# A change to a kernel

A Trainium2 kernel in raw Bass. Each change is traced through the code before it is run; then its result is given, and at the end why.

## The inputs

From the reference program:

~~~python
D_MODEL = 1024
BATCH = 1
SEQ = 256
DEPTH = 1
HEAD_DIM = 64
DA_HEADS = 4
DA_QK = DA_HEADS * 2 * HEAD_DIM
DA_V = DA_HEADS * 2 * HEAD_DIM
NA_HEADS = 8
NA_W = NA_HEADS * HEAD_DIM
GRID_W = 64
NA_ROWS = 8
NA_COLS = 16
Q_BLOCK = 128
D_FF = int(math.ceil(8 * D_MODEL / 3 / 256) * 256)
IN_COLS = 2 * DA_QK + DA_V + 3 * NA_W + 2 * D_MODEL
EPS = 1e-6
NEG = -1e30
MLA_HEADS = 8
MLA_NOPE_DIM = 64
MLA_ROPE_DIM = 32
MLA_QK_DIM = MLA_NOPE_DIM + MLA_ROPE_DIM
MLA_V_DIM = 64
MLA_WIDTH = MLA_HEADS * MLA_V_DIM
MLA_Q_RANK = 384
MLA_KV_RANK = 256
ROPE_THETA = 10000.0
GLA_HEADS = 4
GLA_DV = D_MODEL // 2
GLA_DK = GLA_DV // 2
GLA_HEAD_K = GLA_DK // GLA_HEADS
GLA_HEAD_V = GLA_DV // GLA_HEADS
GLA_GATE_RANK = 16
GLA_GATE_TAU = 16.0
GLA_CHUNK = 64
D_FF_2 = -(-8 * D_MODEL // (3 * 256)) * 256
NORM_EPS = 1e-6
IN_SIZES = (MLA_Q_RANK, MLA_KV_RANK, MLA_ROPE_DIM,
            GLA_DK, GLA_DK, GLA_DV, GLA_GATE_RANK, GLA_DV,
            D_MODEL, D_MODEL)
def setup_inputs(seed=0):
    out = dict(first_inputs(seed))
    for name, value in second_inputs(seed + 1).items():
        if name != "x":
            out[name + "_2"] = value
    return out
def setup_inputs(seed=0):
    import zlib
    import numpy as np
    out = dict(_drawn_inputs(seed))
    spreads = {}
    factors = {'subln_w': 3.056,
     'rpb': 2.714,
     'post_mix_w': 2.982,
     'pre_ffn_w': 3.124,
     'post_ffn_w': 4.538,
     'ln_mix_2': 6.456,
     'mla_norm_cq_2': 8.0,
     'mla_norm_ckv_2': 8.0,
     'gla_b_gate_2': 6.942,
     'gla_norm_2': 8.0,
     'ln_ffn_2': 16.566,
     'final_norm_2': 8.075}
    for name, (base, spread) in spreads.items():
        noise = np.random.default_rng([zlib.crc32(name.encode()), seed]).standard_normal(out[name].shape)
        drawn = base * np.exp(spread * noise) if base else spread * noise
        out[name] = __import__('jax').numpy.asarray(drawn.astype(out[name].dtype))
    for name, factor in factors.items():
        out[name] = (out[name] * factor).astype(out[name].dtype)
    return out
~~~

## The kernel

This version passes the check below. Parts that the changes do not touch are left out, as marked.

~~~python
import math
from contextlib import ExitStack
import concourse.bass as bass
from concourse import mybir
F32 = mybir.dt.float32
F32R = mybir.dt.float32r
BF16 = mybir.dt.bfloat16
I32 = mybir.dt.int32
U32 = mybir.dt.uint32
ALU = mybir.AluOpType
ACT = mybir.ActivationFunctionType
AX = mybir.AxisListType
P = 128
SEQ = 256
TOKS = SEQ // P
D = 1024
KD = D // P
# ... lines 18 to 22 left out
DA_HEADS, NA_HEADS, HD = 4, 8, 64
# ... lines 24 to 26 left out
MLA_H, NOPE, ROPE, MLA_QK, MLA_V = 8, 64, 32, 96, 64
Q_RANK, KV_RANK = 384, 256
GLA_H, GLA_DK, GLA_DV, GLA_CHUNK = 4, 64, 128, 64
LEVELS = (32, 16, 8, 4, 2, 1)
GAIN_COLS = {"pre_mix_w": (0, 8), "pre_ffn_w": (8, 8), "ln_mix_2": (16, 8), "ln_ffn_2": (24, 8),
# ... lines 32 to 37 stand in the diff
    ("v_a_q_b", ("w_in",), KD, ((0, 1024, 512, 0), (0, 1536, 512, 512))),
    ("k_b_v_b", ("w_in",), KD, ((0, 2048, 512, 0), (0, 2560, 512, 512))),
# ... lines 40 to 62 left out
SC = {s[0]: s for s in SUPER}
# ... lines 64 to 93 left out
    name, kt = UNITS[u]
# ... lines 95 to 97 left out
    name, kt = UNITS[u]
# ... lines 99 to 105 left out
def timeline(last=None):
    out = []
    def do(*step):
        return ("do",) + step
# ... lines 110 to 122 left out
    def run(name, sizes, after={}, halves=False):
        first, n = 0, SC[name][2]
        for size in sizes:
            for t in range(TOKS):
                kts = range(first, first + size)
# ... lines 128 to 145 left out
        after = {(1, 1): [do("ffn_turn", f"{up}5", 1)]}
# ... lines 147 to 167 left out
    for i in range(8):
# ... lines 169 to 175 left out
        q[e + 3] += [do("pv", "da", i), do("da_out", i)]
        if i % 4 == 3:
            q[e + 4].append(do("da_norm", i // 4))
# ... lines 179 to 189 stand in the diff
    mm("k_b_v_b", 4, q[0:8], 1, 2)
    mm("gate_a", 4, q[8:16], 1, 2)
# ... lines 192 to 200 left out
    run("gla_qk", [4, 4], {(0, 0): [do("latent_turn", 0)], (0, 2): [do("gate_lr_turn", 1)],
                           (1, 0): [do("latent_turn", 1)], (1, 2): [do("decay_logits")],
                           (1, 7): [do("decay_sums")]})
# ... lines 204 to 216 stand in the diff
    mm("gla_v_og", 4, g[0:8], 1, 2)
    run("uq", [3])
# ... lines 219 to 221 left out
    m[0] = [do("mla_turn", 0), do("gla_heads", 1)]
    m[1] = [do("mla_turn", 1)]
    m[2] = [do("turn_y", "gla", 0)]
# ... lines 225 to 234 stand in the diff
    run("mla_o", [4], {(1, 2): [do("norm_turn", "merged2", 0)]})
    run("out2", [4, 4], {(0, 2): [do("norm_turn", "merged2", 1)], (1, 5): [do("norm_turn", "ffn2", 0)]})
    ffn("up2", "down2", "ffn2", None)
    return out
def program(nc, known, last, ins, out):
    marks, counts, sems = {}, {}, {}
    steps = timeline(last)
    ctx = ExitStack()
    with ctx:
        def tick(name, key=None, by=1):
            if name not in sems:
                sems[name] = ctx.enter_context(nc.semaphore(name))
            counts[name] = counts.get(name, 0) + by
            marks[name, key] = counts[name]
            return sems[name], by
        def at(name, key=None):
            if name not in sems:
                sems[name] = ctx.enter_context(nc.semaphore(name))
            return sems[name], known.get((name, key), 1) if known else 1
        def last_of(name):
            return sems[name], counts[name]
        def sb(name, shape, dtype=F32, scope=ctx):
# ... lines 257 to 260 left out
        lo = sb("weights_low", [P, RING, 1024], F32R)
        row = sb("row", [P, TOKS, D])
        hT = [sb("h_high", [P, KD, SEQ], F32R), sb("h_low", [P, KD, SEQ], F32R)]
        yT = [sb("y_high", [P, KD, SEQ], F32R), sb("y_low", [P, KD, SEQ], F32R)]
        gain = sb("gain", [P, D])
        ident = sb("ident", [P, P])
# ... lines 267 to 269 left out
        after = sb("sum_after", [P, P])
        lmask = sb("level_mask", [P, 7, GLA_CHUNK])
# ... lines 272 to 283 left out
        def sb1(name, shape, dtype=F32):
# ... lines 285 to 300 left out
        with ExitStack() as s:
            gqk = sb("gla_qk", [P, TOKS, 512], F32, s)
            gv = sb("gla_v", [P, TOKS, 512], F32, s)
            gqT = sb("gla_q_T", [P, 2, SEQ], F32, s)
            gkT = sb("gla_k_T", [P, 2, SEQ], F32, s)
# ... lines 306 to 309 left out
            ED = sb("level_decay", [P, 2, SEQ], F32, s)
            QE = sb("level_decay_2", [P, 2, SEQ], F32, s)
            gz, EDs = QE, (ED, QE, gl)
            AC = sb("gla_attn_parts", [P, 2, 4, GLA_CHUNK], F32, s)
# ... lines 314 to 337 left out
        acc = ctx.enter_context(nc.psum_tensor("acc", [P, 4, 512], F32))
        aux = [ctx.enter_context(nc.psum_tensor(f"aux{i}", [P, 512], F32)) for i in range(4)]
# ... lines 340 to 343 left out
        def stat(key, n=1):
            if key not in cols:
                cols[key] = free_col[0]
                free_col[0] += n
                assert free_col[0] <= 256
            return stats[:, cols[key]:cols[key] + n]
# ... lines 350 to 402 left out
        def att_q(kind, hb, i):
            qt, n = divmod(i, 4)
# ... lines 405 to 408 left out
        def att_k(kind, hb, i):
            qt, n = divmod(i, 4)
# ... lines 411 to 413 left out
        def att_keys(kind, i):
            return (i // 4 + 1) * P if kind == "mla" else SEQ
        bank_of, busy_until = {}, [-1] * 4
# ... lines 417 to 420 left out
        for i, st in enumerate(steps):
            if st[0] != "do":
                continue
            kind, *a = st[1:]
# ... lines 425 to 431 stand in the diff
                for e in range(2):
                    key = (a[0], 2 * a[1] + e)
                    bank_of[key] = min(range(4), key=lambda n: busy_until[n])
# ... lines 435 to 446 left out
        probs = {"da": T1, "na": T1, "mla": T2}
        probs_T = {"da": PT1, "na": PT1, "mla": PT2}
        block = ctx.enter_context(nc.Block())
        @block.sync
        def _(sp):
# ... lines 452 to 459 left out
            def weights(u):
                name = UNITS[u][0]
                slot = u % RING
# ... lines 463 to 466 left out
                for m, kt, c, w, d in loads(u):
                    src = dram[SC[name][1][m]][0, kt * P:(kt + n) * P, c:c + w].rearrange("(j p) c -> p j c", p=P)
                    dst = tile[:, :, d:d + w]
                    if n == 1:
                        dst, src = dst[:, 0, :], src[:, 0, :]
# ... lines 472 to 488 left out
            flat = gates1.rearrange("p g t d -> p (g t d)")
            for r in range(2):
                src = bass.AP(tensor=dram["rpb"].tensor,
# ... lines 492 to 522 left out
        def _(act):
# ... lines 524 to 632 left out
            GAIN = {"ffn": ("down", "post_ffn_w"), "mix2": ("final", "final_norm_2")}
            def step(kind, *a):
# ... lines 635 to 645 left out
                elif kind == "norm_turn":
# ... lines 647 to 652 left out
                    if t == TOKS - 1 and tag in GAIN:
                        key, src = GAIN[tag]
                        src = ins[src]
                        src = src if len(src.shape) == 2 else src.rearrange("(a n) -> a n", a=1)
# ... lines 657 to 675 left out
                elif kind == "score":
                    kind, i = a
                    n = att_keys(kind, i)
                    T = probs[kind]
                    act.wait_ge(*at("logits", (kind, i)))
                    for hb in range(2):
# ... lines 682 to 685 left out
                        j.then_inc(*tick("probs", (kind, i)))
                elif kind == "turn_p":
                    kind, i = a
                    act.wait_ge(*at("turned", ("p", kind, i)))
                    if i >= 2:
                        act.wait_ge(*at("pv_done", (kind, i - 2)))
                    w = {"da": 1, "na": 2, "mla": 2}[kind]
                    n = att_keys(kind, i)
                    nc.scalar.activation(
                        probs_T[kind][:, i % 2, 0:w * 256].rearrange("p (h n) -> p h n", h=w)[:, :, 0:n],
                        aux[bank_of[kind, i]][:, 0:w * 256].rearrange("p (h n) -> p h n", h=w)[:, :, 0:n], ACT.Copy)\
                        .then_inc(*tick("turned_out", ("p", kind, i)))
                elif kind == "da_out":
                    i, = a
                    qt, n = divmod(i, 4)
                    act.wait_ge(*at("pv_done", ("da", i)))
                    nc.scalar.activation(row[:, qt, 512 + n * P:512 + n * P + P], aux[bank_of["da", i]][:, 0:P],
                                         ACT.Copy).then_inc(*tick("act", ("da_out", i)))
                    if i >= 2:
                        act.wait_ge(*at("sumsq", ("da_head", i - 2)))
                    junk = lam_in[:, 2 * (i % 2):2 * (i % 2) + 2, :].rearrange("p a b -> p (a b)")
                    nc.scalar.activation(junk, aux[bank_of["da", i]][:, 0:P], ACT.Square,
                                         accum_out=stat(("ss", ("da", qt)), 4)[:, n:n + 1])\
# ... lines 709 to 714 stand in the diff
                elif kind == "ffn_turn":
                    name, t = a
# ... lines 717 to 724 left out
                elif kind == "gla_qk_turn":
                    t, = a
                    act.wait_ge(*at("turned", ("gla_qk", t)))
# ... lines 728 to 731 left out
                    i.then_inc(*tick("turned_out", ("gla_qk", t)))
                elif kind == "gate_lr_turn":
                    t, = a
                    act.wait_ge(*at("turned", ("lr", t)))
                    nc.scalar.activation(lrT[:, t * P:(t + 1) * P], aux[2 + t][0:16, 0:P], ACT.Copy)\
                        .then_inc(*tick("turned_out", ("lr", t)))
# ... lines 738 to 743 left out
                elif kind == "decay_sums":
                    act.wait_ge(*at("gla_done", "sums"))
# ... lines 746 to 749 left out
                elif kind == "decay_q":
                    act.wait_ge(*at("act", "bT"))
                    act.wait_ge(*at("pool", "attn_zero"))
# ... lines 753 to 759 left out
                elif kind == "gla_decay":
                    n, = a
                    e = EDs[n % 3]
# ... lines 763 to 769 stand in the diff
                            nc.scalar.activation(AT[s, :, :, hb, c, :].rearrange("p t f i -> p (t f) i"),
                                                 AC[s, hb, :, :], ACT.Copy).then_inc(*tick("act", "attn_blocks"))
                elif kind == "gla_output":
                    t, = a
                    act.wait_ge(*at("gla_done", ("out", t)))
# ... lines 775 to 778 left out
                elif kind == "mla_turn":
                    t, = a
                    for b in range(4):
                        act.wait_ge(*at("turned", ("mla", t, b)))
                        dst = (qmT, kmT)[b // 2]
                        nc.scalar.activation(dst[:, 4 * (b % 2):4 * (b % 2) + 4, t * P:(t + 1) * P],
                                             aux[b][0:MLA_QK, :].rearrange("p (k s) -> p k s", k=4), ACT.Copy)\
                            .then_inc(*tick("turned_out", ("mla", t, b)))
            def load_gains(name):
                c, n = GAIN_COLS[name]
                src = ins[name].rearrange("a (n p) -> (a n) p", p=P)
                act.dma_start(grow[c:c + n, :], src).then_inc(
# ... lines 791 to 812 left out
        def _(pe):
            reader = {}
# ... lines 815 to 823 left out
            def fill_zeros(n):
                for _ in range(n):
                    nc.tensor.matmul(aux[2][:, 0:P], row[:, 0, 0:P], row[:, 0, 0:P], start=True, stop=True)
            def into(bank):
                if bank in reader:
                    pe.wait_ge(*at(*reader[bank]))
            def turn(key, bank, tiles, read):
                into(bank)
                for n, src in enumerate(tiles):
                    w = src.shape[-1]
                    i = nc.tensor.transpose(aux[bank][0:w, n * P:(n + 1) * P], src, ident[:, :])
                i.then_inc(*tick("turned", key))
                reader[bank] = read
            def slices(ap, n):
                return [ap[:, k * P:(k + 1) * P] for k in range(n)]
# ... lines 839 to 842 left out
            def product(name, t, kt, half_):
# ... lines 844 to 846 left out
                kts = SC[name][2]
                tag = OPERAND_READY.get(name)
                late_low = None
                if kt == 0:
# ... lines 851 to 857 stand in the diff
                if kt == 4 and tag in NORMED:
                    pe.wait_ge(*at("turned_low", (tag, t, 1)))
                if name in ("down", "down2") and kt % 4 == 0:
                    pe.wait_ge(*at("turned_low", (name.replace("down", "up") + str(kt // 4), t)))
# ... lines 862 to 864 left out
                sl = slice(t * P, (t + 1) * P)
                if late_low and name != "qk_a":
                    passes = ((xh, hi), (xh, lo), (xl, hi))
# ... lines 868 to 874 stand in the diff
                    if late_low and lhs is xl:
                        pe.wait_ge(*at(*late_low))
                    if half_ is not None:
# ... lines 878 to 907 left out
            def step(kind, *a):
                if kind == "norm_turn":
                    tag, t, *part = a
                    src = row if tag.startswith("merged") else x
                    for b in part or range(2):
                        if tag == "mix":
                            pe.wait_ge(*at(f"x_loaded{t}_{b}"))
                        elif tag.startswith("merged"):
# ... lines 916 to 921 stand in the diff
                    into(2)
                    fill(a[0])
# ... lines 924 to 929 left out
                elif kind == "qk_a_turn":
                    t, = a
                    pe.wait_ge(*at("acc_act", ("qk_a", t)))
                    for b, r in ((0, ("vec", ("q_a", t))), (1, ("turned_out", ("k_a", t)))):
                        turn(("qk_a", t, b), 2 * t + b, slices(row[:, t, 512 * b:512 * b + 512], 4), r)
                elif kind in ("q_b_turn", "k_b_turn"):
                    t, = a
                    pe.wait_ge(*at("acc_act", ("v_a_q_b" if kind == "q_b_turn" else "k_b_v_b", t)))
                    turn((kind[:3], t), bank_of[kind[:3], t], slices(row[:, t, 0:512], 4),
                         ("turned_out", (kind[:3], t)))
                elif kind == "pair":
                    kind, j = a
                    if j == 0:
                        if kind == "da":
                            pe.wait_ge(*at("vec", ("q_a", 1)))
                            pe.wait_ge(*at("turned_out", ("k_a", 1)))
# ... lines 946 to 959 left out
                elif kind == "score":
# ... lines 961 to 963 left out
                    if i == 0:
                        pe.wait_ge(*at("turned_out", ("mla", 1, 3)))
                    bank = bank_of[kind, i]
# ... lines 967 to 972 left out
                    reader[bank] = ("logits", (kind, i))
# ... lines 974 to 980 stand in the diff
                        for kt in range(att_keys(kind, i) // P):
                            m = nc.tensor.transpose(aux[bank][:, hb * 256 + kt * P:hb * 256 + (kt + 1) * P],
                                                    T[:, i % 2, hb * 256 + kt * P:hb * 256 + (kt + 1) * P],
                                                    ident[:, :])
                    m.then_inc(*tick("turned", ("p", kind, i)))
                    reader[bank] = ("turned_out", ("p", kind, i))
                elif kind == "pv":
                    kind, i = a
                    qt, n = divmod(i, 4)
                    pe.wait_ge(*at("turned_out", ("p", kind, i)))
                    if i == 0:
                        v, s = {"da": (va, ("acc_vec", ("v_a_q_b", 1))), "na": (vb, ("acc_vec", ("k_b_v_b", 1))),
                                "mla": (vm, ("acc_vec", ("ukv", 1)))}[kind]
                        pe.wait_ge(*at(*s))
# ... lines 995 to 1010 stand in the diff
                           "na": row[:, t, 512:1024]}[kind]
                    pe.wait_ge(*at("vec", ("y", kind, t)))
                    turn(("y", kind, t), bank_of["y", kind, t], slices(src, 4), ("turned_low", ("y", kind, t)))
# ... lines 1014 to 1024 left out
                elif kind == "gla_qk_turn":
                    t, = a
                    pe.wait_ge(*at("acc_act", ("gla_qk", t)))
# ... lines 1028 to 1032 left out
                elif kind == "decay_logits":
                    into(0)
                    pe.wait_ge(*at("small2_loaded"))
                    pe.wait_ge(*at("turned_out", ("lr", 1)))
# ... lines 1037 to 1039 left out
                    m.then_inc(*tick("gla_done", "logits"))
                    reader[0] = ("vec", "z")
                elif kind == "decay_sums":
# ... lines 1043 to 1052 left out
                        m = nc.tensor.matmul(aux[1][:, t * 256:t * 256 + 256], after[:, :], gl[:, t, :],
                                             start=True, stop=True)
# ... lines 1055 to 1081 stand in the diff
                    into(3)
                    pe.wait_ge(*at("acc_vec", ("gla_v_og", 1)))
                    for c, b, col in ((0, 2, 0), (2, 2, 256), (1, 3, 0)):
# ... lines 1085 to 1090 left out
                    m.then_inc(*tick("gla_done", "state"))
                    reader[2] = reader[3] = ("vec", "states")
                elif kind == "gla_output":
# ... lines 1094 to 1096 left out
                    pe.wait_ge(*at("act", "attn_blocks"))
                    bank = bank_of["out", t]
# ... lines 1099 to 1113 left out
                    m.then_inc(*tick("gla_done", ("out", t)))
                    reader[bank] = ("act", ("gla_sq", t))
                elif kind == "mla_turn":
# ... lines 1117 to 1119 left out
                    pe.wait_ge(*at("acc_act", ("ukv", t)))
                    for b in range(4):
                        src = (row[:, t, 0:768].rearrange("p (h d) -> p h d", h=MLA_H), ktm[:, t, :, :])[b // 2]
# ... lines 1123 to 1129 stand in the diff
            reader[3] = ("gains", 0)
            for st in steps:
                if st == ("do", "norm_turn", "mix", 1, 0):
# ... lines 1133 to 1136 left out
        def _(dve):
# ... lines 1138 to 1160 left out
            def then(i):
                i.then_inc(*tick("vec_chain"))
                dve.wait_ge(*last_of("vec_chain"))
            def signal(i, name, key, wait=False):
                i.then_inc(*tick(name, key))
                if wait:
                    dve.wait_ge(*last_of(name))
            def turned_low(key, bank, n, dst, kt0, t, scale=1.0):
# ... lines 1169 to 1177 left out
            def bcast(ap, n):
                return ap.rearrange("p (k o) -> p k o", o=1).to_broadcast([P, ap.shape[1], n])
            def residual(name, t, c, b):
                src = aux[0][:, 0:256] if b == 2 else acc[:, 2 * t + b, :]
# ... lines 1182 to 1208 left out
                    signal(nc.vector.tensor_scalar(va[:, t, :], a0, scaled("mix", t), None, ALU.mult),
                           "acc_vec", (name, t))
                elif name == "k_b_v_b":
                    signal(nc.vector.tensor_scalar(vb[:, t, :], a1, scaled("mix", t), None, ALU.mult),
                           "acc_vec", (name, t))
# ... lines 1214 to 1219 left out
                    i = nc.vector.scalar_tensor_tensor(two(g), acc_of(t), scaled("mix", t), two(bias),
                                                       ALU.mult, ALU.add)
# ... lines 1222 to 1302 left out
                    signal(nc.vector.tensor_copy(ktm[:, t, :, NOPE:MLA_QK], k), "vec", ("k_rotated", t))
# ... lines 1304 to 1308 left out
            def step(kind, *a):
# ... lines 1310 to 1318 left out
                elif kind == "bias":
# ... lines 1320 to 1323 left out
                    flat = gates1.rearrange("p g t d -> p (g t d)")
# ... lines 1325 to 1328 left out
                    signal(nc.vector.tensor_tensor(nbias[:, :, n, :], far, w, ALU.subtract), "vec", ("bias", n))
                elif kind == "distance":
# ... lines 1331 to 1334 left out
                    signal(nc.vector.tensor_scalar(lam[:, 2:3], lam[:, 2:3], -(0.8 - 0.6), None, ALU.add), "vec",
                           "lambda", True)
                elif kind == "norm_turn":
# ... lines 1338 to 1351 stand in the diff
                elif kind == "gain_turn":
                    dve.wait_ge(*at("gains_turned", 1))
# ... lines 1354 to 1356 left out
                elif kind == "qk_a_turn":
                    t, = a
                    dve.wait_ge(*at("turned", ("qk_a", t, 0)))
# ... lines 1360 to 1362 left out
                elif kind == "score":
                    kind, i = a
                    qt, n = divmod(i, 4)
                    T = probs[kind]
                    keys = att_keys(kind, i)
# ... lines 1368 to 1372 left out
                    if i >= 2:
                        dve.wait_ge(*at("turned", ("p", kind, i - 2)))
                    elif kind == "na":
                        dve.wait_ge(*at("turned", ("p", "da", 6 + i)))
                    for hb in range(2):
                        if kind == "da":
                            add, scale = dist[:, qt, :], 4.0 ** -(n + 1)
                        elif kind == "na":
                            add, scale = nbias[:, 2 * n + hb, 2 - 2 * qt:6 - 2 * qt, :].rearrange(
                                "p t j -> p (t j)"), 1.0
                        else:
                            add, scale = causal[:, SEQ - keys:SEQ], MLA_QK ** -0.5
# ... lines 1385 to 1389 left out
                elif kind == "combine":
                    i, = a
                    T = T1[:, i % 2, :]
                    dve.wait_ge(*at("probs", ("da", i)))
# ... lines 1394 to 1402 left out
                elif kind == "da_heads":
                    qt, = a
                    dve.wait_ge(*at("rstd", ("da", qt)))
                    o = ob1[:, qt, :].rearrange("p (h d) -> p h d", h=4)
# ... lines 1407 to 1424 stand in the diff
                elif kind == "ffn_turn":
                    name, t = a
# ... lines 1427 to 1442 left out
                elif kind == "decay_logits":
                    dve.wait_ge(*at("gla_done", "logits"))
# ... lines 1445 to 1452 left out
                elif kind == "gla_decay":
                    n, = a
                    m = LEVELS[n]
# ... lines 1456 to 1462 stand in the diff
                    nc.vector.tensor_tensor(e[:, :, 0:m], ref, b[:, :, 0:m], ALU.subtract)\
                        .then_inc(*tick("vec", ("level_diff", n)))
                    nc.vector.tensor_tensor(e[:, :, m:2 * m], b[:, :, m:2 * m], ref, ALU.subtract)\
                        .then_inc(*tick("vec", ("level_diff", n)))
# ... lines 1467 to 1472 stand in the diff
                        nc.vector.tensor_tensor(e[:, :, half_], e[:, :, half_], T[:, :, half_], ALU.mult)\
                            .then_inc(*tick("vec", ("level_k", n)))
                elif kind == "decay_k":
                    dve.wait_ge(*at("act", "kdec_exp"))
                    dve.wait_ge(*at("acc_act", ("gla_qk", 1)))
                    signal(nc.vector.tensor_tensor(kdec[:, :, :], kdec[:, :, :], gqk[:, :, 256:512], ALU.mult),
                           "vec", "kdec")
                elif kind == "decay_q":
                    dve.wait_ge(*at("act", "dchunk"))
                    for hb in range(2):
# ... lines 1483 to 1506 stand in the diff
                    then(nc.vector.tensor_copy(ST[:, 0, :, :].rearrange("p f e -> p (f e)"), aux[2][:, 0:256]))
                    for c, b, col in ((1, 3, 0), (2, 2, 256)):
# ... lines 1509 to 1566 left out
        def _(pool):
            g = nc.gpsimd
            def then(i):
                i.then_inc(*tick("pool_chain"))
                pool.wait_ge(*last_of("pool_chain"))
            def done(i, name, key):
                i.then_inc(*tick(name, key))
                pool.wait_ge(*last_of(name))
# ... lines 1575 to 1683 left out
            for t in range(TOKS):
                rstd("sumsq", ("mix", t), D)
            for i, st in enumerate(steps):
                if st == ("do", "latent_turn", 0):
# ... lines 1688 to 1695 stand in the diff
                    take_half(*st[1:])
                elif st[0] in ("mm", "ahead"):
                    continue
# ... lines 1699 to 1728 left out
~~~

## The check

Each version is built for the chip and then run in the instruction-level simulator with its race detector on. The run must end, and the outputs must be finite and agree with the reference within bounds. A version can fail by a data race, a semaphore race, a deadlock, NaN or inf, wrong values, a read of memory that it has not written, or a refusal by the build. The simulator fills memory that was never written with NaN and refuses most reads of bytes that still belong to an earlier tile.

## Change 1, to the kernel above

~~~diff
--- before.py
+++ after.py
@@ -32,6 +32,7 @@
              "mla_norm_cq_2": (32, 3), "mla_norm_ckv_2": (35, 2), "subln_w": (37, 1), "gla_norm_2": (38, 1)}
 N_GAIN = 39
 RING = 9
+TILED = ("na", "mla")
 PIECES = (slice(0, 512), slice(512, 768), slice(768, 1024))
 SUPER = [
     ("qk_a", ("w_in",), KD, ((0, 0, 512, 0), (0, 512, 512, 512))),
@@ -179,11 +180,10 @@
             q[e + 5].append(do("da_heads", i // 4))
             q[20 + i // 4].append(do("turn_y", "da", i // 4))
         q[10 + e].append(do("score", "na", i))
+        q[11 + e].append(do("share", "na", i))
         q[12 + e].append(do("turn_p", "na", i))
         q[13 + e] += [do("pv", "na", i), do("heads_out", "na", i)]
-        if i % 4 == 3:
-            q[22 + i // 4].append(do("turn_y", "na", i // 4))
-    FIRST_OF = ("q_b_turn", "k_b_turn", "pv", "da_out", "heads_out", "turn_p", "combine", "pair", "score",
+    FIRST_OF = ("q_b_turn", "k_b_turn", "pv", "da_out", "heads_out", "turn_p", "combine", "share", "pair", "score",
                 "da_norm", "da_heads", "turn_y")
     order = lambda slot: sorted(slot, key=lambda st: FIRST_OF.index(st[1]) if st[1] in FIRST_OF else -1)
     q = [order(slot) for slot in q]
@@ -204,13 +204,17 @@
     g = [[] for _ in range(16)]
     g[0] = [do("gla_qk_turn", 0), do("gla_decay", 0)]
     g[1] = [do("gla_qk_turn", 1), do("gla_decay", 1)]
-    for n, slot in enumerate((2, 3, 4, 6, 8, 10)):
-        g[slot] = [do("gla_level", n), do("gla_keys", n)] + ([do("gla_decay", n + 2)] if n + 2 < len(LEVELS) else [])
+    g[2] = [do("gla_diag"), do("gla_keys", 0), do("gla_decay", 2)]
+    g[3] = [do("gla_keys", 1)]
+    g[4] = [do("gla_levels", 0), do("gla_keys", 2), do("gla_decay", 3)]
     g[5] = [do("rope_k")]
+    g[6] = [do("gla_keys", 3), do("gla_decay", 4)]
     g[7] = [do("decay_k")]
+    g[8] = [do("gla_levels", 1), do("gla_keys", 4), do("gla_decay", 5)]
     g[9] = [do("decay_q")]
+    g[10] = [do("gla_keys", 5)]
     g[11] = [do("gla_state")]
-    g[12] = [do("gla_level", len(LEVELS)), do("attn_blocks")]
+    g[12] = [do("gla_levels", 2), do("attn_blocks")]
     g[13] = [do("gla_output", 0)]
     g[14] = [do("gla_output", 1)]
     g[15] = [do("gla_heads", 0)]
@@ -225,10 +229,9 @@
     m[3] = [do("turn_y", "gla", 1)]
     for i in range(8):
         m[i + 2].append(do("score", "mla", i))
+        m[i + 3].append(do("share", "mla", i))
         m[i + 4].append(do("turn_p", "mla", i))
         m[i + 5] += [do("pv", "mla", i), do("heads_out", "mla", i)]
-        if i % 4 == 3:
-            m[i + 7].append(do("turn_y", "mla", i // 4))
     m = [order(slot) for slot in m]
     mm("gate_b2", 4, m[0:8], 1, 2)
     mm("gla_o", 4, m[8:16], 0, 1)
@@ -425,7 +428,7 @@
             if kind in ("norm_turn", "qk_a_turn", "latent_turn"):
                 for b in (2 * a[1 if kind == "norm_turn" else 0], 2 * a[1 if kind == "norm_turn" else 0] + 1):
                     busy_until[b] = max(busy_until[b], i)
-            elif kind in ("mla_turn", "gla_level", "gla_state", "decay_sums", "gla_qk_turn"):
+            elif kind in ("mla_turn", "gla_levels", "gla_state", "decay_sums", "gla_qk_turn"):
                 for b in range(4):
                     busy_until[b] = max(busy_until[b], i)
             elif kind == "pair":
@@ -709,6 +712,13 @@
                         .then_inc(*tick("sumsq", ("da_head", i)))
                     if n == 3:
                         marks["sumsq", ("da", qt)] = counts["sumsq"]
+                elif kind == "heads_out" and a[0] in TILED:
+                    kind, i = a
+                    qt, n = divmod(i, 4)
+                    act.wait_ge(*at("pv_done", (kind, i)))
+                    nc.scalar.activation(yT[0][:, {"na": 4, "mla": 0}[kind] + n, qt * P:(qt + 1) * P],
+                                         aux[bank_of[kind, i]][:, 0:P], ACT.Copy)\
+                        .then_inc(*tick("turned_high", ("heads", kind, i)))
                 elif kind == "turn_y":
                     kind, t = a
                     turned_high(("y", kind, t), bank_of["y", kind, t], 4, yT, {"da": 0, "na": 4, "mla": 0, "gla": 4}[kind], t)
@@ -763,7 +773,7 @@
                     act.wait_ge(*at("vec", ("level_diff", n)))
                     nc.scalar.activation(e[:, :, :], e[:, :, :], ACT.Exp).then_inc(*tick("act", ("level_exp", n)))
                 elif kind == "attn_blocks":
-                    act.wait_ge(*at("vec", ("level", len(LEVELS))))
+                    act.wait_ge(*at("vec", ("level", len(LEVELS) - 1)))
                     for c in range(2):
                         s = slice(c * 64, c * 64 + 64)
                         for hb in range(2):
@@ -851,7 +861,10 @@
                     for s in acc_reader.get(t, ()):
                         pe.wait_ge(*at(*s))
                     if tag in NORMED:
-                        pe.wait_ge(*at("turned_high_vec" if (name, t) == ("qk_a", 0) else "turned_high", (tag, t, 0)))
+                        if (name, t) == ("qk_a", 0):
+                            pe.wait_ge(*at("turned_high_vec", "mix_first"))
+                        else:
+                            pe.wait_ge(*at("turned_high", (tag, t, 0)))
                         late_low = ("turned_low", (tag, t, 0))
                     elif tag:
                         pe.wait_ge(*at("turned_low", operand_key(tag, t)))
@@ -868,7 +881,7 @@
                 else:
                     passes = ((xh, hi), (xl, hi), (xh, lo))
                 for n, (lhs, w) in enumerate(passes):
-                    if u == 0 and t == 0 and w is lo:
+                    if u == 0 and t == 0 and lhs is xl:
                         step("norm_turn", "mix", 1, 0)
                     if t == 0 and w is lo:
                         pe.wait_ge(*at("low_ready", (u, kt) if u else "left"))
@@ -916,6 +929,10 @@
                             pe.wait_ge(*at("merged", (tag, t, b)))
                         else:
                             pe.wait_ge(*at("residual", (TURN_READY[tag][1], t, b)))
+                        if (tag, t, b) == ("mix", 0, 0):
+                            turn("mix_first", 1, slices(src[:, 0, 0:256], 2), ("turned_low", "mix_first"))
+                            turn((tag, t, b), 0, slices(src[:, 0, 256:512], 2), ("turned_low", (tag, t, b)))
+                            continue
                         turn((tag, t, b), 2 * t + b, slices(src[:, t, 512 * b:512 * b + 512], 4),
                              ("turned_low", (tag, t, b)))
                 elif kind == "warm":
@@ -974,7 +991,8 @@
                 elif kind == "turn_p":
                     kind, i = a
                     T = probs[kind]
-                    pe.wait_ge(*at(*((("vec", ("combined", i)) if kind == "da" else ("probs", (kind, i))))))
+                    pe.wait_ge(*(at("vec", ("combined", i)) if kind == "da" else at("vec", ("share", kind, i)) if kind in TILED else
+                                  at("probs", (kind, i))))
                     bank = bank_of[kind, i]
                     into(bank)
                     for hb in range(1 if kind == "da" else 2):
@@ -995,16 +1013,27 @@
                     v = {"da": va, "na": vb, "mla": vm}[kind]
                     bank = bank_of[kind, i]
                     kts = att_keys(kind, i) // P
-                    for hb in range(1 if kind == "da" else 2):
-                        c = slice(n * P, n * P + P) if kind == "da" else \
-                            slice((2 * n + hb) * HD, (2 * n + hb) * HD + HD)
-                        d = slice(0, P) if kind == "da" else slice(hb * HD, hb * HD + HD)
-                        for kt in range(kts):
-                            m = nc.tensor.matmul(aux[bank][:, d],
+                    if kind not in TILED:
+                        for hb in range(1 if kind == "da" else 2):
+                            c = slice(n * P, n * P + P) if kind == "da" else \
+                                slice((2 * n + hb) * HD, (2 * n + hb) * HD + HD)
+                            d = slice(0, P) if kind == "da" else slice(hb * HD, hb * HD + HD)
+                            for kt in range(kts):
+                                m = nc.tensor.matmul(aux[bank][:, d],
+                                                     probs_T[kind][:, i % 2, hb * 256 + kt * P:hb * 256 + (kt + 1) * P],
+                                                     v[:, kt, c], start=(kt == 0), stop=(kt == kts - 1))
+                        m.then_inc(*tick("pv_done", (kind, i)))
+                        reader[bank] = ("sumsq", ("da_head", i)) if kind == "da" else ("vec", ("heads", kind, i))
+                        return
+                    for kt in range(kts):
+                        for hb in range(2):
+                            c = (2 * n + hb) * HD
+                            m = nc.tensor.matmul(aux[bank][hb * HD:hb * HD + HD, 0:P], v[:, kt, c:c + HD],
                                                  probs_T[kind][:, i % 2, hb * 256 + kt * P:hb * 256 + (kt + 1) * P],
-                                                 v[:, kt, c], start=(kt == 0), stop=(kt == kts - 1))
-                    m.then_inc(*tick("pv_done", (kind, i)))
-                    reader[bank] = ("sumsq", ("da_head", i)) if kind == "da" else ("vec", ("heads", kind, i))
+                                                 start=(kt == 0), stop=(kt == kts - 1))
+                            if kt == kts - 1:
+                                m.then_inc(*tick("pv_done", (kind, i)))
+                    reader[bank] = ("turned_low", ("heads", kind, i))
                 elif kind == "turn_y":
                     kind, t = a
                     src = {"gla": ob2[:, t, :], "mla": ob2[:, t, :], "da": ob1[:, t, :],
@@ -1055,27 +1084,26 @@
                     m.then_inc(*tick("gla_done", "sums"))
                     reader[0] = ("act", "bT")
                     reader[1] = ("act", "kdec_exp")
-                elif kind == "gla_level":
-                    n, = a
-                    if n == 0:
-                        pe.wait_ge(*at("turned_out", ("gla_qk", 1)))
-                        q, k = gqT, gkT
-                    else:
-                        pe.wait_ge(*at("vec", ("level_k", n - 1)))
-                        q = k = EDs[(n - 1) % 3]
-                    for hb in range(2):
-                        b = 2 * (n % 2) + hb
+                elif kind == "gla_levels":
+                    j, = a
+                    banks_ = (2 * (j % 2), 2 * (j % 2) + 1)
+                    for b in banks_:
                         into(b)
-                        r = slice(hb * 64, hb * 64 + 64)
-                        for t in range(TOKS):
-                            for f in range(2):
-                                for c in range(2):
-                                    s = slice(t * P + c * 64, t * P + c * 64 + 64)
-                                    m = nc.tensor.matmul(
-                                        aux[b][c * 64:c * 64 + 64, (2 * t + f) * 64:(2 * t + f) * 64 + 64],
-                                        k[r, f, s], q[r, f, s], start=True, stop=True)
-                        reader[b] = ("vec", ("level", n))
-                    m.then_inc(*tick("gla_done", ("level", n)))
+                    for n in (2 * j, 2 * j + 1):
+                        pe.wait_ge(*at("vec", ("level_k", n)))
+                        e = EDs[n % 3]
+                        for hb, b in enumerate(banks_):
+                            r = slice(hb * 64, hb * 64 + 64)
+                            for t in range(TOKS):
+                                for f in range(2):
+                                    col = 256 * (n % 2) + (2 * t + f) * 64
+                                    for c in range(2):
+                                        s = slice(t * P + c * 64, t * P + c * 64 + 64)
+                                        m = nc.tensor.matmul(aux[b][c * 64:c * 64 + 64, col:col + 64],
+                                                             e[r, f, s], e[r, f, s], start=True, stop=True)
+                    m.then_inc(*tick("gla_done", ("levels", j)))
+                    for b in banks_:
+                        reader[b] = ("vec", ("level", 2 * j + 1))
                 elif kind == "gla_state":
                     pe.wait_ge(*at("vec", "kdec"))
                     into(2)
@@ -1123,7 +1151,7 @@
                         turn(("mla", t, b), b, [src[:, 4 * (b % 2) + n, :] for n in range(4)],
                              ("turned_out", ("mla", t, b)))
             pe.wait_ge(*at("vec", "zeros"))
-            fill_zeros(8)
+            fill_zeros(7)
             pe.wait_ge(*at("pool", "ident"))
             pe.wait_ge(*at("first_gain"))
             nc.tensor.transpose(aux[3][:, 0:KD], grow[0:KD, :], ident[0:KD, 0:KD]).then_inc(*tick("gains_turned", 0))
@@ -1338,14 +1366,18 @@
                     tag, t, *part = a
                     for b in part or range(2):
                         if (tag, t, b) == ("mix", 0, 0):
-                            dve.wait_ge(*at("turned", (tag, t, b)))
-                            signal(nc.vector.tensor_copy(hT[0][:, 0:4, 0:P],
-                                                         aux[0][:, :].rearrange("p (k s) -> p k s", k=4)),
-                                   "turned_high_vec", (tag, t, b))
-                            dve.wait_ge(*at("turned_high_vec", (tag, t, b)))
-                            nc.vector.tensor_tensor(hT[1][:, 0:4, 0:P], aux[0][:, :].rearrange("p (k s) -> p k s", k=4),
-                                                    hT[0][:, 0:4, 0:P].bitcast(F32), ALU.subtract)\
-                                .then_inc(*tick("turned_low", (tag, t, b)))
+                            parts = ((0, 1, "mix_first"), (2, 0, (tag, t, b)))
+                            for k, bank, key in parts:
+                                dve.wait_ge(*at("turned", key))
+                                signal(nc.vector.tensor_copy(hT[0][:, k:k + 2, 0:P], aux[bank][:, 0:2 * P]
+                                                             .rearrange("p (k s) -> p k s", k=2)),
+                                       "turned_high_vec", key)
+                            for k, bank, key in parts:
+                                dve.wait_ge(*at("turned_high_vec", key))
+                                nc.vector.tensor_tensor(hT[1][:, k:k + 2, 0:P], aux[bank][:, 0:2 * P]
+                                                        .rearrange("p (k s) -> p k s", k=2),
+                                                        hT[0][:, k:k + 2, 0:P].bitcast(F32), ALU.subtract)\
+                                    .then_inc(*tick("turned_low", key))
                             continue
                         turned_low((tag, t, b), 2 * t + b, 4, hT, 4 * b, t,
                                    0.5 if tag.startswith("merged") else 1.0)
@@ -1407,18 +1439,27 @@
                     signal(nc.vector.tensor_tensor(o, row[:, qt, 512:1024].rearrange("p (h d) -> p h d", h=4),
                                                    bcast(stat(("rstd", ("da", qt)), 4), P), ALU.mult),
                            "vec", ("y", "da", qt))
-                elif kind == "heads_out":
+                elif kind == "share":
                     kind, i = a
                     qt, n = divmod(i, 4)
-                    dve.wait_ge(*at("pv_done", (kind, i)))
+                    keys = att_keys(kind, i)
+                    T = probs[kind][:, i % 2, :]
+                    dve.wait_ge(*at("probs", (kind, i)))
                     r = stat(("sum", kind, qt), 8)[:, 2 * n:2 * n + 2]
                     then(nc.vector.reciprocal(r, r))
-                    o = row[:, qt, 512:1024] if kind == "na" else ob2[:, qt, :]
-                    o = o[:, n * P:n * P + P].rearrange("p (h d) -> p h d", h=2)
-                    signal(nc.vector.tensor_tensor(o, aux[bank_of[kind, i]][:, 0:P].rearrange("p (h d) -> p h d", h=2),
-                                                   bcast(r, HD), ALU.mult), "vec", ("heads", kind, i))
+                    for hb in range(2):
+                        p = T[:, hb * 256:hb * 256 + keys]
+                        nc.vector.tensor_scalar(p, p, r[:, hb:hb + 1], None, ALU.mult)\
+                            .then_inc(*tick("vec", ("share", kind, i)))
+                elif kind == "heads_out" and a[0] in TILED:
+                    kind, i = a
+                    qt, n = divmod(i, 4)
+                    dve.wait_ge(*at("turned_high", ("heads", kind, i)))
+                    k, s = {"na": 4, "mla": 0}[kind] + n, slice(qt * P, (qt + 1) * P)
+                    nc.vector.tensor_tensor(yT[1][:, k, s], aux[bank_of[kind, i]][:, 0:P], yT[0][:, k, s].bitcast(F32),
+                                            ALU.subtract).then_inc(*tick("turned_low", ("heads", kind, i)))
                     if n == 3:
-                        marks["vec", ("y", kind, qt)] = counts["vec"]
+                        marks["turned_low", ("y", kind, qt)] = counts["turned_low"]
                 elif kind == "turn_y":
                     kind, t = a
                     turned_low(("y", kind, t), bank_of["y", kind, t], 4, yT, {"da": 0, "na": 4, "mla": 0, "gla": 4}[kind], t)
@@ -1456,7 +1497,7 @@
                     if n == 0:
                         dve.wait_ge(*at("act", "bT"))
                     if n >= 3:
-                        dve.wait_ge(*at("gla_done", ("level", n - 2)))
+                        dve.wait_ge(*at("gla_done", ("levels", (n - 3) // 2)))
                     b = bT.rearrange("p f (b s) -> p (f b) s", s=2 * m)
                     e = EDs[n % 3].rearrange("p f (b s) -> p (f b) s", s=2 * m)
                     ref = b[:, :, m - 1:m].to_broadcast([P, 512 // (2 * m), m])
@@ -1467,6 +1508,8 @@
                 elif kind == "gla_keys":
                     n, = a
                     m = LEVELS[n]
+                    if n == 0:
+                        dve.wait_ge(*at("turned_out", ("gla_qk", TOKS - 1)))
                     dve.wait_ge(*at("act", ("level_exp", n)))
                     e, k, q = (T.rearrange("p f (b s) -> p (f b) s", s=2 * m) for T in (EDs[n % 3], gkT, gqT))
                     for half_, T in ((slice(0, m), k), (slice(m, 2 * m), q)):
@@ -1483,24 +1526,37 @@
                         s = slice(hb * 64, hb * 64 + 64)
                         signal(nc.vector.tensor_tensor(qdec[s, hb, :, :], qdec[s, hb, :, :], gqT[s, :, :], ALU.mult),
                                "vec", "qdec")
-                elif kind == "gla_level":
-                    n, = a
-                    dve.wait_ge(*at("gla_done", ("level", n)))
-                    if n == 0:
-                        dve.wait_ge(*at("pool", "attn_zero"))
-                        dve.wait_ge(*at("pool", "level_masks"))
-                    else:
-                        dve.wait_ge(*at("vec", ("level", n - 1)))
-                    w = 2 * LEVELS[n - 1] if n else 1
-                    upper = slice(w // 2, w)
-                    mask = lmask[:, n, :].bitcast(U32).rearrange("p (o b s) -> p o b s", o=1, s=w)[:, :, :, upper]
-                    shape = [P, 4, GLA_CHUNK // w, w - w // 2]
+                elif kind == "gla_diag":
+                    dve.wait_ge(*at("acc_act", ("gla_qk", TOKS - 1)))
+                    flat = rt.rearrange("p a h b d -> p (a h b d)")
+                    then(nc.vector.scalar_tensor_tensor(
+                        flat.rearrange("p (t f) -> p t f", t=TOKS), gqk[:, :, 0:256], GLA_DK ** -0.5,
+                        gqk[:, :, 256:512], ALU.mult, ALU.mult))
+                    dot = stat("gla_diag", 8)
+                    then(nc.vector.tensor_reduce(dot, flat.rearrange("p (k d) -> p k d", d=GLA_DK), AX.X, ALU.add))
+                    dve.wait_ge(*at("pool", "level_masks"))
+                    mask = lmask[:, 0, :].rearrange("p (o s) -> p o s", o=1).to_broadcast([P, 4, GLA_CHUNK])
                     for hb in range(2):
-                        i = nc.vector.copy_predicated(
-                            AC[:, hb, :, :].rearrange("p k (b s) -> p k b s", s=w)[:, :, :, upper],
-                            mask.to_broadcast(shape),
-                            aux[2 * (n % 2) + hb][:, 0:256].rearrange("p (k b s) -> p k b s", k=4, s=w)[:, :, :, upper])
-                        i.then_inc(*tick("vec", ("level", n)))
+                        nc.vector.tensor_tensor(AC[:, hb, :, :], mask,
+                                                bcast(dot.rearrange("p (k b) -> p b k", b=2)[:, hb, :], GLA_CHUNK),
+                                                ALU.mult).then_inc(*tick("vec", "diag"))
+                elif kind == "gla_levels":
+                    j, = a
+                    dve.wait_ge(*at("gla_done", ("levels", j)))
+                    for n in (2 * j, 2 * j + 1):
+                        dve.wait_ge(*at("vec", ("level", n - 1) if n else "diag"))
+                        w = 2 * LEVELS[n]
+                        upper = slice(w // 2, w)
+                        mask = lmask[:, n + 1, :].bitcast(U32).rearrange("p (o b s) -> p o b s", o=1, s=w)[:, :, :, upper]
+                        shape = [P, 4, GLA_CHUNK // w, w - w // 2]
+                        c = 256 * (n % 2)
+                        for hb in range(2):
+                            i = nc.vector.copy_predicated(
+                                AC[:, hb, :, :].rearrange("p k (b s) -> p k b s", s=w)[:, :, :, upper],
+                                mask.to_broadcast(shape),
+                                aux[2 * (j % 2) + hb][:, c:c + 256]
+                                .rearrange("p (k b s) -> p k b s", k=4, s=w)[:, :, :, upper])
+                            i.then_inc(*tick("vec", ("level", n)))
                 elif kind == "gla_state":
                     dve.wait_ge(*at("gla_done", "state"))
                     dve.wait_ge(*at("act", "dchunk"))
@@ -1688,8 +1744,7 @@
                     pool.wait_ge(*at("mm_done", ("down", 1)))
                     for n in range(2):
                         then(g.memset(qdec[64 - 64 * n:128 - 64 * n, n, :, :], 0.0))
-                    then(g.memset(AT[:, :, :, :, :, :].rearrange("p a b c d e -> p (a b c d e)"), 0.0))
-                    done(g.memset(AC[:, :, :, :].rearrange("p a b c -> p (a b c)"), 0.0), "pool", "attn_zero")
+                    done(g.memset(AT[:, :, :, :, :, :].rearrange("p a b c d e -> p (a b c d e)"), 0.0), "pool", "attn_zero")
                 if st[0] == "take":
                     take(*st[1:])
                 elif st[0] == "take_half":
~~~

### Trace

1. Hunks in order.
- a. `TILED = ("na", "mla")`.
- b. Timeline: `share` for na at `q[11 + e]`, `turn_y` na removed, `share` added to `FIRST_OF`.
- c. GLA slots: `gla_diag`, `gla_levels` 0..2 at g[4], g[8], g[12]; decay 3..5 moved.
- d. `share` for mla at `m[i + 3]`, `turn_y` mla removed.
- e. Bank planner: `gla_levels` replaces `gla_level`.
- f. ACT `heads_out`: `aux[bank]` to `yT[0]`, ticks `turned_high`.
- g. `attn_blocks` waits on level 5.
- h. First product waits on `turned_high_vec` "mix_first".
- i. `norm_turn` mix 1,0 is issued at `lhs is xl`.
- j. PE: the mix (0,0) turn is split over aux1 and aux0.
- k. `turn_p` waits on `vec` share.
- l. `pv` for tiled kinds: transposed output, partitions `hb*64`.
- m. PE `gla_levels`: two levels per bank pair.
- n. `fill_zeros(7)`.
- o. DVE: split copy and subtract.
- p. DVE `share`, `heads_out` to `yT[1]`.
- q. `gla_decay` waits on `levels`.
- r. `gla_keys` 0 waits on `turned_out`.
- s. DVE `gla_diag` (`rt`, `gqk`, `AC`, new stat) and `gla_levels`.
- t. Pool: the `AC` memset is removed.

2. Hunks h, j, o. PE turns columns 0:256 of x into aux1 (tick "mix_first") and 256:512 into aux0. DVE copies aux1 to `hT[0][:, 0:2, 0:P]`, then aux0 to `hT[0][:, 2:4, 0:P]`, each with its own tick of `turned_high_vec`: values 1 and 2. The subtracts follow, ticking `turned_low` "mix_first" and then (mix,0,0). Is aux1 safe when b=1 turns into bank `2*0+1`? `turn` sets `reader[1] = ("turned_low", "mix_first")` and `into(1)` waits on it. Closed.

3. Does the product read `hT[0]` slices 2 and 3 unordered? At kt=0, `product("qk_a", 0, ...)` waits on `turned_high_vec` >= 1 only, which covers slices 0:2. `late_low` is set to `("turned_low", (tag, t, 0))` and `if late_low and lhs is xl: pe.wait_ge(*at(*late_low))` runs within kt=0. That tick comes from the second subtract, issued after `dve.wait_ge(turned_high_vec, (mix,0,0))` = 2. So PE holds value 2 transitively before kt=2. The first subtract's tick is lower on the same DVE semaphore, so `hT[1][:, 0:2]` is covered too.

4. Hunk i. For `qk_a` the passes are `(xh, hi), (xl, hi), (xh, lo)`; the turn moves from pass 3 to pass 2, ahead of the `late_low` wait. It writes aux2 and waits on `x_loaded1_0`, a DMA. DVE handles (mix,0,0) without anything from that turn, so no cycle forms. One pass has `lhs is xl`, as one had `w is lo`, so the count per product call is unchanged. `fill_zeros(7)` only drops one dummy matmul.

5. Hunks b, d, k, p: `share`. It waits on `probs` (ACT's exp and sum), `then(reciprocal)` waits on its own completion, and two in-place `tensor_scalar` ops write disjoint halves, each ticking; the mark holds the second tick. `turn_p` waits on it. The next DVE write to slot `i % 2` is score i+2, which waits on `turned ("p", kind, i)`. Queue order for na: share i in slot 11+e, `turn_p` i in 12+e; `FIRST_OF` puts `turn_p` before score, so no wait points forward. For mla with qt=0, keys=128 and only 0:128 of each half is scaled, matching what `turn_p` transposes.

6. Hunk l. `lhsT = v[:, kt, c:c+64]` is [128 keys, 64], rhs is `probs_T` [128 keys, 128 queries], output [64 features, 128 queries] at partition 0 or 64. For na the order is kt0/hb0 start, kt0/hb1 start, kt1/hb0, kt1/hb1. Does the second start clear the first group's bits? The Trainium skill, "PSUM — Partial Sum Buffer", says a first matmul clears the bank only over the quadrants it writes, and groups in different quadrants are independent: hb0 holds quadrants 0-1, hb1 holds 2-3. Closed. The output start partition gives the column tile, 0 or 64, both legal. The bank's previous reader is the ACT copy behind `turned_out ("p", kind, i)`, waited on at the top of `pv`. Head `2n+hb` lands in feature `n*128 + hb*64`, which matches `yT` slice `4+n` or `n`.

7. Hunks f, p: `heads_out`. ACT waits on `pv_done`, whose mark is the second tick; DVE waits on `turned_high`, so the two engines never share the bank. `reader[bank]` is DVE's tick. At n=3 the mark `("y", kind, qt)` on `turned_low` covers all four slices for the consumer.

8. Is the earlier write of `yT` ordered after earlier readers? na writes `yT[:, 4:8]`, and the printed order has `qk_a`, `v_a_q_b`, `k_b_v_b`, `gate_a` ahead, with no turn into `yT` before. mla writes `yT[:, 0:4]`, last read by earlier products on PE. ACT waits on `pv_done`, a later matmul; the Trainium skill, "TensorE: Matmul & The Clock Gate", states matmuls start and end in program order. `gla_o` runs beside m[8:16] on the gla slices 4:8, disjoint. The operand-slice lines of `product` are left out.

9. Hunks c, m, q: `EDs` rotation. Buffers: level 0,3 in ED; 1,4 in QE; 2,5 in gl. DVE order: decay0, decay1, diag, keys0, decay2, keys1, levels0, keys2, decay3, keys3, decay4, levels1, keys4, decay5, keys5, levels2.
- decay3 (ED) waits on levels `(3-3)//2 = 0`, reader of ED and QE.
- decay4 (QE) waits on levels 0. Correct.
- decay5 (gl) waits on levels 1, reader of gl (level 2).
PE levels1 needs `level_k` 2 and 3, issued at g[4], g[6]; levels2 needs 4 and 5, at g[8], g[10]. All earlier in DVE's queue.

10. Banks for `gla_levels`: j=0 uses 0,1; j=1 uses 2,3; j=2 uses 0,1 after `into`, waiting on level 1. `gla_state` at g[11] enters 2,3 after level 3. Row tile hb maps to its own bank `banks_[hb]`, so two row tiles never share one. Columns reach 256+192+64 = 512. Every matmul has `start=True, stop=True`, so cleared bits lose no data. DVE reads after the single final tick. Old step n used `EDs[(n-1)%3]` with `lmask[:, n]`; new n uses `EDs[n%3]` with `lmask[:, n+1]`, the same pairing. `attn_blocks` waits on level 5, the last.

11. Hunks r, s, t: `gla_diag`. The old level-0 PE wait on `turned_out` is replaced by the wait in `gla_keys` 0. The product q·k is [P, 2, 256]; `dot` has 8 columns, index t*4+head, with head = 2f+hb, so `(k b)` gives k=(t,f), as `AC[:, hb]` needs. Partition is the token within t, c*64+s. The two multiplies write all of `AC`, replacing the memset; level 0 waits on "diag". `attn_zero` now ticks on the `AT` memset, still present for `decay_q`.

12. Open points in `gla_diag`. Is `lmask[:, 0, :]` a float 0/1 mask? It is F32 and was only bitcast as a predicate; its construction is left out. Whether `GLA_DK ** -0.5` is applied to `gqT` alone is left out. The declaration of `rt` and the free stat columns are left out. The `attn_zero` wait is gone before the first `AC` write, but diag waits on `acc_act ("gla_qk", 1)`, downstream of matmuls after "down".

13. No printed line yields a fault. The riskiest new access is the read of `hT[0][:, 2:4]` behind a wait for "mix_first" only, closed by `pe.wait_ge(*at(*late_low))`; next comes the float use of `lmask` and reuse of `rt`. A pass is forecast.

Verdict before the run: it passes the check (chance of passing: 73 in 100).

### Result

The version passed the check.

## Why change 1 passed

A near version failed with a data race:

~~~text
PsumBankConflict: PSUM bank conflict (core 0): DVE READ(aux0) and the earlier PE WRITE(aux0) both use PSUM bank 4, partitions 0-31, and nothing orders them: the earlier instruction is PE instruction #12 and engine DVE is only synchronized with PE instructions through #10.
Prior Instruction I-1980 :  PE Matmult out=[dt.float32@aux0_set+384:[[512, 128], [1, 128]]] in=[dt.float32@ident_set:[[128, 128], [1, 128]], dt.float32@x_set+384:[[2048, 128], [1, 128]]] start_tensor_calc=True stop_tensor_calc=True is_transpose=True tile_size=(128, 128) tile_position=(0, 0)  update:S[turned]++1
[cut]
~~~

From that version to this one:

~~~diff
--- before.py
+++ after.py
@@ -931,9 +931,6 @@
                             pe.wait_ge(*at("residual", (TURN_READY[tag][1], t, b)))
                         if (tag, t, b) == ("mix", 0, 0):
-                            turn("mix_first", 0, slices(src[:, 0, 0:256], 2), ("turned_low", (tag, t, b)))
-                            for n in (2, 3):
-                                i = nc.tensor.transpose(aux[0][:, n * P:(n + 1) * P], src[:, 0, n * P:(n + 1) * P],
-                                                        ident[:, :])
-                            i.then_inc(*tick("turned", (tag, t, b)))
+                            turn("mix_first", 1, slices(src[:, 0, 0:256], 2), ("turned_low", "mix_first"))
+                            turn((tag, t, b), 0, slices(src[:, 0, 256:512], 2), ("turned_low", (tag, t, b)))
                             continue
                         turn((tag, t, b), 2 * t + b, slices(src[:, t, 512 * b:512 * b + 512], 4),
@@ -1370,13 +1367,16 @@
                     for b in part or range(2):
                         if (tag, t, b) == ("mix", 0, 0):
-                            for n, key in ((0, "mix_first"), (2, (tag, t, b))):
+                            parts = ((0, 1, "mix_first"), (2, 0, (tag, t, b)))
+                            for k, bank, key in parts:
                                 dve.wait_ge(*at("turned", key))
-                                signal(nc.vector.tensor_copy(hT[0][:, n:n + 2, 0:P], aux[0][:, n * P:n * P + 2 * P]
+                                signal(nc.vector.tensor_copy(hT[0][:, k:k + 2, 0:P], aux[bank][:, 0:2 * P]
                                                              .rearrange("p (k s) -> p k s", k=2)),
                                        "turned_high_vec", key)
-                            dve.wait_ge(*at("turned_high_vec", (tag, t, b)))
-                            nc.vector.tensor_tensor(hT[1][:, 0:4, 0:P], aux[0][:, :].rearrange("p (k s) -> p k s", k=4),
-                                                    hT[0][:, 0:4, 0:P].bitcast(F32), ALU.subtract)\
-                                .then_inc(*tick("turned_low", (tag, t, b)))
+                            for k, bank, key in parts:
+                                dve.wait_ge(*at("turned_high_vec", key))
+                                nc.vector.tensor_tensor(hT[1][:, k:k + 2, 0:P], aux[bank][:, 0:2 * P]
+                                                        .rearrange("p (k s) -> p k s", k=2),
+                                                        hT[0][:, k:k + 2, 0:P].bitcast(F32), ALU.subtract)\
+                                    .then_inc(*tick("turned_low", key))
                             continue
                         turned_low((tag, t, b), 2 * t + b, 4, hT, 4 * b, t,
~~~

The change holds at the split first turn of x, where DVE starts reading PSUM after two transposes while PE is still transposing the other two. The passing version sends the halves to different banks: `turn("mix_first", 1, slices(src[:, 0, 0:256], 2), ...)` writes aux1, and `turn((tag, t, b), 0, slices(src[:, 0, 256:512], 2), ...)` writes aux0. DVE reads each bank only after `dve.wait_ge(*at("turned", key))` for that bank's own last transpose.

The near version put all four transposes into aux0 and let DVE copy columns 0:256 after the "mix_first" tick alone. The message matches: I-1980 writes `aux0_set+384` (n=3, 3×128), is PE instruction #12, and DVE was synchronized only through #10, two transposes earlier. The DVE read is not printed; it is likely that first `tensor_copy`. The columns were disjoint, but the Trainium skill, "PSUM — Partial Sum Buffer", states that two engines on one bank and quadrant collide even at different addresses; message and skill agree.

The later turn into bank `2*0+1` is held by `into(bank)` on `("turned_low", "mix_first")`, ticked by DVE's last read of aux1. Before the change DVE waited for one tick after all four transposes. The chip was not run.

The trace in hindsight. Step 2 decided it: the halves land in aux1 and aux0, and `into(1)` waits on "mix_first". It did not pose the bank collision that the separate banks prevent. Step 3 closed the reads of `hT[0]` slices 2 and 3 through `late_low`.



Step 8 rested on the left-out operand lines of `product`. Step 12's doubts (float `lmask[:, 0, :]`, placement of `GLA_DK ** -0.5`, size and reuse of `rt`, free stat columns) rested on left-out lines; the pass settles them in the simulator, for these inputs.

To carry over. When a group of PE writes into PSUM is split so that another engine can start reading early, check that the early part sits in its own bank (or quadrant), since disjoint columns of one bank still collide. Then check that the next writer of the borrowed bank waits on its last reader.
